# A change to a kernel

A Trainium2 kernel in raw Bass. Each change is traced through the code before it is run; then its result is given, and at the end why.

## The inputs

From the reference program:

~~~python
D_MODEL = 1024
BATCH = 1
SEQ = 256
DEPTH = 1
D_MIX = D_MODEL
D_POOL = D_MIX // 2
D_ATTN = D_MIX - D_POOL
POOL_WINDOWS = (2, 4, 8, 16)
N_POOL_GROUPS = len(POOL_WINDOWS)
POOL_GROUP_DIM = D_POOL // N_POOL_GROUPS
HEAD_DIM = 64
N_HEADS = D_ATTN // HEAD_DIM
DILATION_PAIRS = ((128, 1), (512, 4), (2048, 16))
Q_BLOCK = 128
D_PROJ_IN = D_POOL + 3 * D_ATTN
D_FF = 2816
N_MOD = 9
EPS = 1e-6
DEPTH_2 = 2
N_MIXERS = 2
N_HEADS_2 = D_MODEL // HEAD_DIM
MIX_WIDTH = N_HEADS_2 * HEAD_DIM
N_KV_A = max(1, N_HEADS_2 // 8)
N_KV_B = max(1, N_HEADS_2 // 4)
WINDOW = 128
MOBA_BLOCK = 256
MOBA_TOPK = 3
MOBA_Q_CHUNK = 16
ROPE_THETA = 10000.0
NORM_EPS = 1e-5
NEG = -1e30
N_LAYERS_A = (DEPTH_2 + 1) // 2
N_LAYERS_B = DEPTH_2 // 2
IN_A = 2 * MIX_WIDTH + 2 * N_KV_A * HEAD_DIM
IN_B = 2 * MIX_WIDTH + 2 * N_KV_B * HEAD_DIM
_drawn_inputs = setup_inputs
def setup_inputs(seed=0):
    out = dict(first_inputs(seed))
    for name, value in second_inputs(seed + 1).items():
        if name != "x":
            out[name + "_2"] = value
    return out
def setup_inputs(seed=0):
    import zlib
    import numpy as np
    out = dict(_drawn_inputs(seed))
    spreads = {}
    factors = {'b_ada': 2.69,
     'g_ffn1': 7.367,
     'g_mix': 4.872,
     'pool_scale': 5.284,
     'g_ffn2': 7.279,
     'norm_g_2': 8.0,
     'sinks_a_2': 5.317,
     'final_g_2': 2.943}
    for name, (base, spread) in spreads.items():
        noise = np.random.default_rng([zlib.crc32(name.encode()), seed]).standard_normal(out[name].shape)
        drawn = base * np.exp(spread * noise) if base else spread * noise
        out[name] = jnp.asarray(drawn.astype(out[name].dtype))
    for name, factor in factors.items():
        out[name] = (out[name] * factor).astype(out[name].dtype)
    return out
~~~

## The kernel

This version passes the check below. Parts that the changes do not touch are left out, as marked.

~~~python
from contextlib import ExitStack
import numpy as np
import concourse.bass as bass
from concourse import mybir
F32 = mybir.dt.float32
F32R = mybir.dt.float32r
ALU = mybir.AluOpType
ACT = mybir.ActivationFunctionType
AX_X = mybir.AxisListType.X
P = 128
S = 256
D = 1024
DC = D // P
F = 2816
UC = 256
UNIT = DC * UC
FB = F // UC
# ... lines 18 to 21 left out
SCALE = HD ** -0.5
MOD_UNITS = 9 * D // UC
MOD_START = 2 * D // UC
SW = 384
C_IDENT, C_ROT, C_DIST, C_MULT, C_WIN, C_CAUSAL = 0, 128, 256, 640, 1024, 1408
# ... lines 27 to 49 left out
        out[:, C_COUNT + 16 * g:C_COUNT + 16 * (g + 1)] = w / np.minimum(np.arange(16) + 1, w)
    return out
# ... lines 52 to 65 stand in the diff
            for i in range(1, 4):
                order += [f"Q{i}", f"TPV{i - 1}", "ROTQ", f"Z{i}", f"SC{i}"]
            order += ["OUTA", "TPV3", "OUTB", "OUT1", "OUT2", "OUT3"]
        for what in order:
# ... lines 70 to 72 left out
            if kind in ("U", "K", "V", "KV", "Q", "Z", "W"):
                st.update(job=True, p=p, first=p == first_job)
# ... lines 75 to 82 left out
                    u += 1
            elif kind in ("ROTK", "ROTQ"):
# ... lines 85 to 92 stand in the diff
                y += 2
            elif kind in ("OUTA", "OUTB", "OUT"):
                st["u"] = u
                st["first_y"] = first_y
                if kind != "OUTA":
# ... lines 98 to 101 left out
        for st, after in zip(steps, steps[1:]):
            st["next"] = after
        if name == "pool":
            u += 3 * FB
        plans[name] = steps
# ... lines 107 to 112 stand in the diff
def build(nc, x, c, w_ada, b_ada, g_ffn1, w1_gate, w1_up, w1_down, g_mix, w_in, w_pool, pool_scale, w_out,
          g_ffn2, w2_gate, w2_up, w2_down, g_final, norm_g_2, w_in_a_2, sinks_a_2, w_in_b_2, w_out_2,
          final_g_2, shape_consts, out):
    with ExitStack() as ctx:
        def sb(name, shape, dt=F32):
            return ctx.enter_context(nc.sbuf_tensor(name, shape, dt))
        def sem(name):
            return ctx.enter_context(nc.semaphore(name))
# ... lines 121 to 123 left out
        ada = sb("ada", [P, 2, DC, UC])
        macc = sb("macc", [P, 2, UC])
# ... lines 126 to 150 left out
        ones = sb("ones", [P, P])
# ... lines 152 to 155 left out
        cT = sb("cT", [P, DC])
# ... lines 157 to 170 left out
        acc = [ctx.enter_context(nc.psum_tensor(f"acc{i}", [P, 512], F32)) for i in range(4)]
        sc = [ctx.enter_context(nc.psum_tensor(f"sc{i}", [P, 512], F32)) for i in range(2)]
        tp0 = ctx.enter_context(nc.psum_tensor("tp0", [P, 512], F32))
        stat = ctx.enter_context(nc.psum_tensor("stat", [P, 512], F32))
# ... lines 175 to 178 left out
        mod0_ps, mod1_ps, mod2_ps = sc[1][:, 0:16], stat[:, S:S + 4], sc[0][:, 0:4]
        rope_c, rope_s = tn[:, 0:2], tn[:, 2:4]
        rowsA = kd[0:72, 0, 0:P]
        rowsB = kd[0:60, 1, 0:P]
# ... lines 183 to 190 left out
        c_mul = cT[:, :].unsqueeze(2).to_broadcast([P, DC, UC])
# ... lines 192 to 199 left out
        rows_in = sem("rows_in")
        x_in = sem("x_in")
        ada0_in = [sem(f"ada0_in{s}") for s in range(5)]
        ada_in = [sem(f"ada_in{s}") for s in range(2)]
        set_done = sem("set_done")
        rows_t = sem("rows_t")
        gains_done = sem("gains_done")
# ... lines 207 to 212 stand in the diff
        res_done = sem("res_done")
        sq_done = sem("sq_done")
# ... lines 215 to 233 left out
        sm_read = sem("sm_read")
# ... lines 235 to 259 left out
        w_ada_v = by_chunk(w_ada[0])
# ... lines 261 to 271 left out
        def head_place(mixer, local):
            kv = {"pool": local // 2, "window": local // 8, "causal": local // 4}[mixer]
            v = {"pool": local, "window": local // 8, "causal": local // 4}[mixer]
            return local % 2, kv, HD * v
        @block.sync
        def _(sp):
            def load_unit(u, view, add=0, reps=None):
                if u >= NS or reps is not None:
# ... lines 280 to 330 stand in the diff
                            continue
                        n = st["i"] if st["kind"] != "OUTB" else 0
                        if st["kind"] in ("OUTB", "OUT"):
                            load_unit(st["u"], out_w[name][:, :, n * UC:(n + 1) * UC])
                        else:
# ... lines 336 to 342 stand in the diff
                    sp.dma_start(sinks[:, :], sinks_a_2.to_broadcast([P, 16])).then_inc(late_in, 16)
            for j in range(4):
                sp.wait_ge(res_out, j + 1)
                sp.dma_start(out[0].rearrange("(b p) n -> p b n", p=P)[:, :, j * UC:(j + 1) * UC],
                             xo[:, :, j * UC:(j + 1) * UC]).then_inc(out_sent, 16)
            sp.wait_ge(out_sent, 64)
        @block.gpsimd
        def _(pool):
            steps = [0]
            def link(ins):
                steps[0] += 1
# ... lines 354 to 371 stand in the diff
                slope = 2.0 ** (-8.0 * (h + 1) / 8)
                link(nc.gpsimd.tensor_scalar(alibi[:, h % 2], consts[:, C_DIST:C_DIST + SW], -slope, None, ALU.mult))
                nc.gpsimd.tensor_tensor(alibi[:, h % 2], alibi[:, h % 2], consts[:, C_MULT:C_MULT + SW],
                                        ALU.add).then_inc(alibi_done, 1)
            def pooling(g):
                src = tmp[:, g]
                own = tmp[:, g, 8:8 + S]
                for i in range(g + 1):
                    to = pw[:, i % 2]
                    link(nc.gpsimd.tensor_tensor(to[:, 8:8 + S], src[:, 8:8 + S], src[:, 8 - 2 ** i:8 - 2 ** i + S],
                                                 ALU.add))
                    src = to
                win = src[:, 8:8 + S]
                link(nc.gpsimd.tensor_scalar(win, win, 1.0 / 2 ** (g + 1), None, ALU.mult))
                link(nc.gpsimd.tensor_tensor(win[:, 0:16], win[:, 0:16],
                                             consts[:, C_COUNT + 16 * g:C_COUNT + 16 * (g + 1)], ALU.mult))
# ... lines 388 to 393 stand in the diff
            pool.wait_ge(hlo_done, FB)
            link(nc.gpsimd.memset(tmp[:, :, 0:8], 0.0))
            for st in PLANS["pool"]:
                if st["kind"] == "U":
                    pool.wait_ge(job_out, st["p"] + 1)
                    pooling(2 * st["i"])
                    pooling(2 * st["i"] + 1)
# ... lines 401 to 410 stand in the diff
                if u >= UNITS:
                    return
                n = 16 * (u // NS + 1)
                act.wait_ge(landed[u % NS], n + 16 * reps if reps is not None else n)
                nc.scalar.activation(whi[:, u % NS], raw[:, u % NS], ACT.Copy).then_inc(hi_done, 1)
# ... lines 416 to 423 left out
            def deviation(k):
                act.wait_ge(ss_done, DC * (k + 1))
                eps = tiny[:, 0:1] if k <= 3 else tiny[:, 1:2]
                nc.scalar.activation(std[:, :], ss_ps, ACT.Sqrt, bias=eps, scale=1.0 / D).then_inc(std_done, 1)
            def norm_high(k):
                for m in range(DC):
# ... lines 430 to 435 stand in the diff
                pair = bank[:, :].rearrange("p (b n) -> p b n", b=2)
                kind, i, mixer = st["kind"], st["i"], st["mixer"]
                if kind == "U":
                    ins = nc.scalar.activation(tmp[:, 2 * i:2 * i + 2, 8:8 + S], pair, ACT.Copy)
                elif kind == "K":
                    to = kd[:, 2 * i:2 * i + 2] if mixer == "pool" else kraw[:, :, :]
                    ins = nc.scalar.activation(to, pair, ACT.Copy)
                elif kind == "V":
                    ins = nc.scalar.activation(vv[:, :, UC * i:UC * (i + 1)], pair, ACT.Copy)
                elif kind == "KV":
# ... lines 446 to 448 left out
                elif kind == "Q":
                    ins = nc.scalar.activation(qT[:, :, :] if mixer == "pool" else qraw[:, :, :], pair, ACT.Copy,
                                               scale=SCALE)
# ... lines 452 to 455 left out
                else:
                    if i:
                        act.wait_ge(ylo_done, st["y"])
                    for n in range(2):
                        ch = 48 + 2 * i + n
# ... lines 461 to 464 left out
                if kind == "W":
                    act.wait_ge(job_out, st["p"] + 1)
                    nc.scalar.activation(yhi[:, 2 * i:2 * i + 2], kraw[:, :, :], ACT.Copy).then_inc(yhi_done, 1)
                else:
                    high(st["u"] + NS)
            def duplicate(st):
                act.wait_ge(rope_done, st["r"] + 1)
                for half in range(2):
                    for src in range(2):
                        if st["mixer"] == "window":
                            to, of = kd[64 * half:64 * half + 64, src], kraw[64 * src:64 * src + 64, 0]
                        else:
                            to, of = kd[64 * half:64 * half + 64, src::2], kraw[64 * src:64 * src + 64, :]
# ... lines 478 to 491 left out
            def probabilities(st, n):
                h = st["h"] + n
                act.wait_ge(tp_done, h + 1)
                nc.scalar.activation(probT[:, h % 2], tp[h % 2][:, 0:SW], ACT.Copy).then_inc(pt_done, 1)
            def outputs(st, early):
# ... lines 497 to 499 left out
                for n in range(2):
# ... lines 501 to 503 left out
                    nc.scalar.activation(yhi[:, y_chunk(st, n)], og[:, g % 2], ACT.Copy).then_inc(yhi_done, 1)
            def mixer(name):
                before = None
                for st in PLANS[name]:
# ... lines 508 to 523 left out
                    elif st["kind"] in ("OUTB", "OUT"):
# ... lines 525 to 527 left out
                        else:
                            k = MIX_NORM[name] + 1
                            act.wait_ge(delta, DC * RESIDUAL[k] + 2 * j + 2)
                            if j == 0:
# ... lines 532 to 537 stand in the diff
                done = (FB * 3 - 1) * f
                def silu(i, reps=None):
                    add = reps if reps is not None else 0
                    if n0 + i > 0:
                        act.wait_ge(hid_done, n0 + i + add)
                    nc.scalar.activation(silu_g, sc[0][:, :].rearrange("p (b n) -> p b n", b=2),
                                         ACT.Silu).then_inc(silu_done, 1)
                def hidden_high(i, reps=None):
                    act.wait_ge(hid_done, n0 + i + 1 + (reps if reps is not None else 0))
                    nc.scalar.activation(hhi[:, :, :], hidden, ACT.Copy).then_inc(hhi_done, 1)
# ... lines 548 to 553 left out
                with act.Fori(0, FB - 1) as j:
                    u = base + 2
# ... lines 556 to 561 left out
                    hidden_high(1, reps=j)
                    high(u + 5, reps=j)
# ... lines 564 to 580 stand in the diff
            high(2)
            ffn(0)
# ... lines 583 to 605 left out
            nc.scalar.activation(fst[:, 1], fst[:, 0], ACT.Sqrt, bias=tiny[:, 1:2], scale=1.0 / D).then_inc(fstd_done, 1)
        @block.vector
        def _(dve):
# ... lines 609 to 613 left out
            def low(u, reps=None):
                if u >= UNITS:
                    return
                dve.wait_ge(hi_done, u + 1 + (3 * reps if reps is not None else 0))
                nc.vector.tensor_tensor(wlo[:, u % NS], raw[:, u % NS], whi[:, u % NS].bitcast(F32),
                                        ALU.subtract).then_inc(lo_done, 1)
            def residual(k, chunks=range(DC)):
                for m in chunks:
# ... lines 622 to 626 left out
                    else:
                        gate = mod[:, 40 + m:41 + m] if k == 2 else gate_h[:, k // 2, m:m + 1]
# ... lines 629 to 631 left out
            def normalise(k):
                dve.wait_ge(std_done, k + 1)
                link(nc.vector.reciprocal(rstd[:, :], std[:, :]))
                for m in range(DC + 1):
                    if m < DC:
                        if k == 3:
                            nc.vector.scalar_tensor_tensor(out=hT[:, m], in0=hT[:, m], scalar=norm_gain(k, m),
                                                           in1=rstd[:, :], op0=ALU.mult,
                                                           op1=ALU.mult).then_inc(res_done, 1)
# ... lines 641 to 643 left out
                        nc.vector.scalar_tensor_tensor(out=tn[:, m % 4], in0=hT[:, m], scalar=norm_gain(k, m),
                                                       in1=rstd[:, :], op0=ALU.mult, op1=ALU.mult).then_inc(t_done, 1)
                    if m > 0 and k != 3:
                        n = m - 1
                        dve.wait_ge(nhi_done, DC * tnum[k] + n + 1)
                        nc.vector.scalar_tensor_tensor(out=nlo[:, n], in0=tn[:, n % 4], scalar=norm_shift(k, n),
# ... lines 650 to 666 stand in the diff
                return nc.vector.scalar_tensor_tensor(
                    out=coefA[:, k], in0=mod[:, 24 * k + 8:24 * k + 16], scalar=1.0,
                    in1=gainT[:, gain_col[k]:gain_col[k] + 8], op0=ALU.add, op1=ALU.mult)
            def job(st):
# ... lines 671 to 675 left out
                elif st["kind"] == "Q" and st["next"]["kind"] in ("TPV", "ROTK") or st["kind"] == "Z":
# ... lines 677 to 679 left out
            def rope(st):
# ... lines 681 to 684 left out
                if one:
                    src, ps = kraw[:, 0], rot_ps[:, 0:S]
                    a, b, to, co, si = rope_c[:, 0], rope_s[:, 0], kraw[:, 0], cos1, sin1
                else:
                    src = kraw[:, :, :] if st["kind"] == "ROTK" else qraw[:, :, :]
                    ps = rot_ps[:, :].rearrange("p (b n) -> p b n", b=2)
                    a, b, co, si = rope_c, rope_s, cos2, sin2
                    to = kraw[:, :, :] if st["kind"] == "ROTK" else qT[:, :, :]
                nc.vector.tensor_tensor(a, src, co, ALU.mult).then_inc(dve_step, 1)
# ... lines 694 to 696 left out
                nc.vector.tensor_tensor(to, a, b, ALU.add).then_inc(rope_done, 1)
            def masked_max(st, n):
# ... lines 699 to 704 left out
                else:
                    at = C_WIN if st["mixer"] == "window" else C_CAUSAL
# ... lines 707 to 711 left out
                ins.then_inc(sm_read, 1)
                dve.wait_ge(sm_read, h + 1)
                if st["mixer"] == "window":
                    head = st["local"] + n
                    nc.vector.tensor_scalar(nm[:, s], mx[:, s], sinks[:, head:head + 1], -1.0, ALU.max,
                                            ALU.mult).then_inc(nm_done, 1)
                else:
                    nc.vector.tensor_scalar(nm[:, s], mx[:, s], -1.0, None, ALU.mult).then_inc(nm_done, 1)
# ... lines 720 to 730 left out
            def outputs(st):
                for n in range(2):
# ... lines 733 to 742 left out
                    ch = y_chunk(st, n)
# ... lines 744 to 746 left out
            def mixer(name):
                before, query = None, None
                for st in PLANS[name]:
# ... lines 750 to 771 left out
                    elif kind == "TPV":
# ... lines 773 to 775 left out
                    elif kind in ("OUTB", "OUT"):
                        if name != "causal":
                            residual(MIX_NORM[name] + 1, range(2 * st["i"], 2 * st["i"] + 2))
# ... lines 779 to 784 stand in the diff
            def gate(st):
                dve.wait_ge(job_out, st["p"] + 1)
                pair = acc[st["p"] % 2][:, :].rearrange("p (b n) -> p b n", b=2)
                nc.vector.scalar_tensor_tensor(out=sz[:, :, :], in0=sz[:, :, :], scalar=1.0, in1=pair, op0=ALU.add,
                                               op1=ALU.mult).then_inc(z_done, 1)
            def ffn(f):
                base, n0 = FFN_UNIT[f], FB * f
                done = (FB * 3 - 1) * f
                up_ps = sc[1][:, :].rearrange("p (b n) -> p b n", b=2)
                def hidden_product(i, reps=None):
                    add = reps if reps is not None else 0
                    dve.wait_ge(silu_done, n0 + i + 1 + add)
                    if n0 + i > 0:
                        dve.wait_ge(hlo_done, n0 + i + add)
                    nc.vector.tensor_tensor(hidden, silu_g, up_ps, ALU.mult).then_inc(hid_done, 1)
                def hidden_low(i, reps=None):
                    dve.wait_ge(hhi_done, n0 + i + 1 + (reps if reps is not None else 0))
                    nc.vector.tensor_tensor(hlo[:, :, :], hidden, hhi[:, :, :].bitcast(F32),
                                            ALU.subtract).then_inc(hlo_done, 1)
                low(base + 3)
                dve.wait_ge(ffn_used, done + 2)
# ... lines 806 to 813 stand in the diff
                    dve.wait_ge(ffn_used, 3 * j + (done + 4))
                    hidden_product(1, reps=j)
                    low(u + 4, reps=j)
# ... lines 817 to 831 stand in the diff
                low(base + 3 * FB + 2)
            nc.vector.memset(tiny[:, 0:1], EPS1)
# ... lines 834 to 837 left out
            nc.vector.tensor_copy(gainT[:, :], sc[0][:, 128:188]).then_inc(gains_done, 1)
            dve.wait_ge(c_done, 1)
# ... lines 840 to 845 stand in the diff
            link(coefficient(0))
# ... lines 847 to 853 left out
            dve.wait_ge(mod_done, 32)
# ... lines 855 to 864 left out
            nc.vector.tensor_reduce(fst[:, 0], fss[:, :, :], AX_X, ALU.add).then_inc(fsum_done, 1)
# ... lines 866 to 874 left out
        def _(pe):
            mm = nc.tensor.matmul
            def split_product(to, stat_hi, stat_lo, mov_hi, mov_lo, first, last):
                mm(to, stat_hi, mov_hi, start=first, stop=False, skip_group_check=True)
                mm(to, stat_hi, mov_lo, start=False, stop=False, skip_group_check=True)
                return mm(to, stat_lo, mov_hi, start=False, stop=last, skip_group_check=True)
            def sum_squares(k, m):
# ... lines 882 to 890 stand in the diff
                hi, lo = rows8(whi, slot), rows8(wlo, slot)
                order = [(m, ch) for m in chunks for ch in range(DC)]
                if k is not None:
                    order = [(m, ch) for ch in range(DC) for m in chunks]
                for m, ch in order:
                    if k is not None and m == 0:
                        pe.wait_ge(nlo_done, DC * tnum[k] + ch + 1)
                    at = slice(m * P, (m + 1) * P)
                    ins = split_product(bank[:, m * S:(m + 1) * S], hi[:, ch, at], lo[:, ch, at],
                                        nhi[:, ch], nlo[:, ch], ch == 0 and (k is None or m == 0), ch == DC - 1)
                return ins
            def project_rows(bank, slot, col, width, at0):
                hi, lo = rows8(whi, slot), rows8(wlo, slot)
                for b in range(2):
                    for ch in range(DC):
                        tok = slice(b * P, (b + 1) * P)
                        to = bank[:, at0 + b * width:at0 + (b + 1) * width]
# ... lines 908 to 948 left out
            def rotate(st):
# ... lines 950 to 954 left out
                if st["kind"] == "ROTK" and st["mixer"] == "window":
                    mm(rot_ps[:, 0:S], rotation, kraw[:, 0], start=True, stop=True).then_inc(rot_done, 1)
                else:
                    src = kraw if st["kind"] == "ROTK" else qraw
                    mm(rot_ps[:, :], rotation, src[:, :, :].rearrange("p b n -> p (b n)"), start=True,
                       stop=True).then_inc(rot_done, 1)
# ... lines 961 to 967 stand in the diff
                for n in heads:
                    h = st["h"] + n
                    half, kv, _ = head_place(st["mixer"], st["local"] + n)
                    if h >= 2:
                        pe.wait_ge(sm_read, h - 1)
                    part = slice(64 * half, 64 * half + 64)
                    mm(sc[h % 2][:, 0:P], qT[part, n // 2, 0:P], kd[part, kv, 0:P], start=True, stop=True)
                    mm(sc[h % 2][:, P:SW], qT[part, n // 2, P:S], kd[part, kv, :], start=True,
# ... lines 976 to 984 left out
            def values(st, n):
                h, g = st["h"] + n, st["g"] + n // 2
                half, _, col = head_place(st["mixer"], st["local"] + n)
# ... lines 988 to 991 left out
                to = o_ps[n // 2]
# ... lines 993 to 1008 left out
            def y_ready(st, ch):
                pe.wait_ge(ylo_done, st["first_y"] + (ch // 2 + 1 if ch < 4 else ch - 1)
                           if st["mixer"] == "pool" else st["first_y"] + ch + 1)
            def out_product(st, j, m, chunks, first, last):
                hi, lo = rows8(whi, st["u"] % NS), rows8(wlo, st["u"] % NS)
                at = slice(m * P, (m + 1) * P)
# ... lines 1015 to 1020 left out
            def out_rows(st, j, b, chunks, last):
                hi, lo = rows8(whi, st["u"] % NS), rows8(wlo, st["u"] % NS)
                tok = slice(b * P, (b + 1) * P)
                to = acc[j][:, b * S:(b + 1) * S]
# ... lines 1025 to 1032 left out
            def residual_rows(j):
                for b in range(2):
                    for n in range(2):
                        at = b * S + n * P
# ... lines 1037 to 1079 left out
            def mixer(name):
                before = None
                for st in PLANS[name]:
# ... lines 1083 to 1085 left out
                    elif kind in ("ROTK", "ROTQ"):
                        rotate(st)
                    elif kind == "SC":
                        scores(st, (2, 3) if before["kind"] == "Z" else range(4))
                    elif kind == "TPV":
                        attend(st, before["kind"] == "Q")
# ... lines 1092 to 1097 stand in the diff
            def ffn(f):
                base, n0, k = FFN_UNIT[f], FB * f, FFN_NORM[f]
                def gate(u, i, reps=None, norm=None):
                    add = reps if reps is not None else 0
                    pe.wait_ge(lo_done, u + 1 + 3 * add)
                    if n0 + i > 0:
                        pe.wait_ge(silu_done, n0 + i + add)
                    project(sc[0], u % NS, norm).then_inc(ffn_used, 1)
                def up(u, i, reps=None):
                    add = reps if reps is not None else 0
                    pe.wait_ge(lo_done, u + 1 + 3 * add)
                    if n0 + i > 0:
                        pe.wait_ge(hid_done, n0 + i + add)
                    project(sc[1], u % NS).then_inc(ffn_used, 1)
                def down(u, i, reps=None):
                    add = reps if reps is not None else 0
                    hi, lo = rows2(whi, u % NS), rows2(wlo, u % NS)
                    pe.wait_ge(lo_done, u + 1 + 3 * add)
                    pe.wait_ge(hlo_done, n0 + i + 1 + add)
                    for m in range(DC):
                        for n in range(2):
                            at = slice(m * P, (m + 1) * P)
                            ins = split_product(acc[m // 2][:, (m % 2) * S:(m % 2 + 1) * S], hi[:, n, at], lo[:, n, at],
                                                hhi[:, n], hlo[:, n], False, False)
                        yield m, ins
                gate(base, 0, norm=k)
# ... lines 1124 to 1129 stand in the diff
                    for m, ins in down(base + 4, 0, reps=j):
# ... lines 1131 to 1143 stand in the diff
                sum_squares(k + 1, DC - 2)
                sum_squares(k + 1, DC - 1)
            pe.wait_ge(consts_in, 16)
            pe.wait_ge(rows_in, 128)
            nc.tensor.transpose(sc[0][:, 0:72], rowsA, ident[0:72, 0:72]).then_inc(rows_t, 1)
            nc.tensor.transpose(sc[0][:, 128:188], rowsB, ident[0:60, 0:60]).then_inc(rows_t, 1)
            pe.wait_ge(x_in, 16)
            for m in range(DC):
                for b in range(2):
                    at = (m % 2) * S + b * P
# ... lines 1154 to 1168 stand in the diff
            pe.wait_ge(tables_in, 16)
            mixer("pool")
# ... lines 1171 to 1186 left out
        for st in PLANS[name]:
# ... lines 1188 to 1210 left out
~~~

## The check

Each version is built for the chip and then run in the instruction-level simulator with its race detector on. The run must end, and the outputs must be finite and agree with the reference within bounds. A version can fail by a data race, a semaphore race, a deadlock, NaN or inf, wrong values, a read of memory that it has not written, or a refusal by the build. The simulator fills memory that was never written with NaN and refuses most reads of bytes that still belong to an earlier tile.

## Change 1, to the kernel above

~~~diff
--- before.py
+++ after.py
@@ -52,14 +52,15 @@
 MIX_NORM = {"pool": 1, "window": 4, "causal": 5}
 def mixer_plan():
     u, p, r, h, g, y, z = 3 * FB, 0, 0, 0, 0, 0, 0
+    mods = MOD_START
     plans = {}
     for name in ("pool", "window", "causal"):
         steps = []
         first_job, first_head, first_pair, first_y, first_rot = p, h, g, y, r
         if name == "pool":
-            order = ["U0", "U1", "MOD28", "K0", "K1", "V0", "V1", "Q0", "SC0",
-                     "W0", "W1", "MAC30", "MAC31", "Q1", "TPV0", "SC1",
-                     "OUTA", "TPV1", "OUTB", "MOD30", "MAC32", "MAC33", "OUT1", "OUT2", "MOD32", "OUT3"]
+            order = ["U0", "MAC20", "U1", "K0", "MOD20", "MAC22", "K1", "V0", "MOD22", "MAC24", "V1", "Q0",
+                     "SC0", "MOD24", "MAC26", "W0", "W1", "MOD26", "Q1", "TPV0", "SC1", "MAC28",
+                     "OUTA", "TPV1", "OUTB", "MOD28", "OUT1", "MAC30", "OUT2", "MOD30", "OUT3"]
         else:
             order = ["KV0", "Q0"] if name == "window" else ["K0", "V0", "Q0"]
             order += ["ROTK", "ROTQ", "Z0", "SC0"]
@@ -85,8 +86,11 @@
                 st.update(r=r, p=p - 1 if kind == "ROTQ" else first_job)
                 r += 1
             elif kind == "SC":
-                st.update(h=h, local=h - first_head, rots=r)
+                st.update(h=h, local=h - first_head, rots=r, mods=mods)
                 h += 4
+            elif kind == "MOD":
+                st["h"] = h
+                mods = i + 2
             elif kind == "TPV":
                 st.update(h=first_head + 4 * i, g=g, y=y, local=4 * i)
                 g += 2
@@ -107,6 +111,15 @@
     assert u == 3 * FB + 12 + 3 * FB + 13 + 14
     return plans, u
 PLANS, UNITS = mixer_plan()
+ADA_SLOT = {a: 1 if 9 <= a < 20 else a % 2 for a in range(MOD_START, MOD_UNITS)}
+def ada_landings(a):
+    return 16 * sum(ADA_SLOT[n] == ADA_SLOT[a] for n in range(MOD_START, a + 1))
+def by_act(a):
+    return a % 3 != 2 if a < MOD_START else 20 <= a < 32 and a % 2 == 1
+def products(a, act):
+    return sum(by_act(n) == act for n in range(a + 1))
+def slot_before(a):
+    return max([n for n in range(MOD_START, a) if ADA_SLOT[n] == ADA_SLOT[a]], default=-1) + 1
 FFN_UNIT = (0, 3 * FB + 12)
 FFN_NORM = (0, 2)
 RESIDUAL = {1: 0, 2: 1, 3: 2, 5: 3}
@@ -207,6 +220,7 @@
         c_done = sem("c_done")
         x_t = sem("x_t")
         prod_done = sem("prod_done")
+        aprod_done = sem("aprod_done")
         macc_done = sem("macc_done")
         mod_cols = sem("mod_cols")
         mod_done = sem("mod_done")
@@ -280,51 +294,62 @@
                     sp.wait_ge(lo_done, u - NS + 1 + (3 * reps if reps is not None else 0))
                 sp.dma_start(raw[:, u % NS, :].rearrange("p (c n) -> p c n", c=view.shape[1]),
                              view).then_inc(landed[u % NS], 16)
-            def load_ada(a, col, reps=None):
-                if a >= 10 or reps is not None:
-                    sp.wait_ge(macc_done, a - 9 + (2 * reps if reps is not None else 0))
-                sp.dma_start(ada[:, a % 2], w_ada_v[:, :, bass.ds(col, UC)]).then_inc(ada_in[a % 2], 16)
+            def load_ada(a, reps=None):
+                col = a * UC if reps is None else reps * UC + a * UC
+                if slot_before(a):
+                    sp.wait_ge(macc_done, slot_before(a) + (reps if reps is not None else 0))
+                sp.dma_start(ada[:, ADA_SLOT[a]], w_ada_v[:, :, bass.ds(col, UC)]).then_inc(ada_in[ADA_SLOT[a]], 16)
+            sp.dma_start(rowsB[52:60, :], c.rearrange("a (k p) -> (a k) p", p=P)).then_inc(rows_in, 16)
+            sp.dma_start(rowsB[0:8, :], g_ffn1.rearrange("a (k p) -> (a k) p", p=P)).then_inc(rows_in, 16)
             sp.dma_start(consts[:, 0:P], shape_consts[:, 0:P]).then_inc(consts_in, 16)
             sp.dma_start(rowsA, b_ada.rearrange("a (k p) -> (a k) p", p=P)).then_inc(rows_in, 16)
             sp.dma_start(xo[:, :, :], x[0].rearrange("(b p) n -> p b n", p=P)).then_inc(x_in, 16)
             for a in range(MOD_START):
                 if a >= 5:
-                    sp.wait_ge(mod_cols, a - 4)
+                    sp.wait_ge(macc_done, a - 4)
                 sp.dma_start(start_slots[a % 5], w_ada_v[:, :, a * UC:(a + 1) * UC]).then_inc(ada0_in[a % 5], 16)
-                if a == 5:
-                    sp.wait_ge(mod_cols, 4)
+                if a == 6:
+                    sp.wait_ge(macc_done, 4)
                     load_unit(0, ffn_w[0][0][:, :, 0:UC])
-            sp.wait_ge(mod_cols, 5)
+            sp.wait_ge(macc_done, 5)
             load_unit(1, ffn_w[0][1][:, :, 0:UC])
-            sp.wait_ge(mod_cols, MOD_START)
+            sp.wait_ge(macc_done, 6)
+            load_ada(8)
+            sp.wait_ge(macc_done, MOD_START)
             for f in range(2):
                 base = FFN_UNIT[f]
                 gate, up, down = ffn_w[f]
                 if f == 1:
                     load_unit(base, gate[:, :, 0:UC])
                     load_unit(base + 1, up[:, :, 0:UC])
+                    load_ada(32)
+                    load_ada(33)
                 first = f == 0
                 if first:
                     sp.dma_start(rows8(raw, 2), gate[:, :, UC:2 * UC]).then_inc(landed[2], 16)
+                    load_ada(9)
                     load_unit(3, up[:, :, UC:2 * UC])
                     load_unit(4, down[:, 0:2, :])
-                    load_ada(8, 8 * UC)
-                    load_ada(9, 9 * UC)
                     sp.dma_start(consts[:, P:C_END], shape_consts[:, P:C_END]).then_inc(tables_in, 16)
-                with sp.Fori(1 if first else 0, FB - 1) as j:
-                    u = base + 2
-                    load_unit(u, gate[:, :, bass.ds(j * UC + UC, UC)], reps=j)
-                    load_unit(u + 1, up[:, :, bass.ds(j * UC + UC, UC)], reps=j)
-                    load_unit(u + 2, down[:, bass.ds(j * 2, 2), :], reps=j)
-                    if first:
-                        load_ada(8, j * 2 * UC + 8 * UC, reps=j)
-                        load_ada(9, j * 2 * UC + 9 * UC, reps=j)
+                for start, end in ((1, FB - 1),) if first else ((0, 2), (2, FB - 1)):
+                    with sp.Fori(start, end) as j:
+                        u = base + 2
+                        load_unit(u, gate[:, :, bass.ds(j * UC + UC, UC)], reps=j)
+                        load_unit(u + 1, up[:, :, bass.ds(j * UC + UC, UC)], reps=j)
+                        load_unit(u + 2, down[:, bass.ds(j * 2, 2), :], reps=j)
+                        if first:
+                            load_ada(10, reps=j - 1)
+                    if end == 2:
+                        load_ada(34)
+                        load_ada(35)
+                if first:
+                    load_ada(19)
                 load_unit(base + 32, down[:, 2 * (FB - 1):2 * FB, :])
                 if first:
-                    load_ada(28, 28 * UC)
-                    load_ada(29, 29 * UC)
+                    load_ada(20)
                     sp.dma_start(wpool[:, :, :], w_pool[0].rearrange("g c d -> c g d")).then_inc(wpool_in, 16)
-                    ada_after = {3 * FB + 2: (30, 31), 3 * FB + 9: (32, 33), 3 * FB + 11: (34, 35)}
+                    ada_after = {3 * FB + 1: (21,), 3 * FB + 4: (22, 23), 3 * FB + 6: (24, 25), 3 * FB + 8: (26, 27),
+                                 3 * FB + 10: (28, 29), 3 * FB + 11: (30, 31)}
                 for name in ("pool",) if first else ("window", "causal"):
                     for st in PLANS[name]:
                         if "u" not in st or st["kind"] == "OUTA":
@@ -336,7 +361,7 @@
                             at = first_col[name][st["kind"]] + n * UC
                             load_unit(st["u"], in_w[name][:, :, at:at + UC])
                         for a in ada_after.get(st["u"], ()):
-                            load_ada(a, a * UC)
+                            load_ada(a)
                 if first:
                     sp.dma_start(fgain[:, :], final_g_2.rearrange("(a n) -> a n", a=1).to_broadcast([P, D])
                                  ).then_inc(late_in, 16)
@@ -354,18 +379,22 @@
                 ins.then_inc(pool_step, 1)
                 pool.wait_ge(pool_step, steps[0])
             def product(a, reps=None):
-                n = 16 * ((a - MOD_START) // 2 + 1)
-                pool.wait_ge(ada_in[a % 2], n + 16 * reps if reps is not None else n)
-                nc.gpsimd.tensor_tensor(ada[:, a % 2], ada[:, a % 2], c_mul, ALU.mult).then_inc(prod_done, 1)
+                to = ada[:, ADA_SLOT[a]]
+                pool.wait_ge(ada_in[ADA_SLOT[a]], ada_landings(a) + (16 * reps if reps is not None else 0))
+                nc.gpsimd.tensor_tensor(to, to, c_mul, ALU.mult).then_inc(prod_done, 1)
             nc.gpsimd.memset(ones[:, :], 1.0).then_inc(set_done, 1)
             nc.gpsimd.memset(zero_r[:, :].bitcast(F32), 0.0).then_inc(set_done, 1)
             nc.gpsimd.memset(pw[:, :, :], 0.0).then_inc(set_done, 1)
             pool.wait_ge(c_done, 1)
+            for a in range(MOD_START):
+                if not by_act(a):
+                    pool.wait_ge(ada0_in[a % 5], 16 * (a // 5 + 1))
+                    nc.gpsimd.tensor_tensor(start_slots[a % 5], start_slots[a % 5], c_mul,
+                                            ALU.mult).then_inc(prod_done, 1)
             product(8)
             product(9)
             with pool.Fori(0, FB - 1) as j:
                 product(10, reps=j)
-                product(11, reps=j)
             def bias(h):
                 if h >= 2:
                     pool.wait_ge(sm_read, h - 1)
@@ -388,6 +417,7 @@
                 ins = nc.gpsimd.tensor_tensor(own, win, own, ALU.subtract)
                 ins.then_inc(pooled, 1)
                 pool.wait_ge(pooled, g + 1)
+            product(20)
             pool.wait_ge(tables_in, 16)
             bias(0)
             bias(1)
@@ -401,10 +431,10 @@
                 elif st["kind"] == "SC":
                     for h in range(max(2, 4 * st["i"]), 4 * st["i"] + 4):
                         bias(h)
-                elif st["kind"] == "MAC":
+                elif st["kind"] == "MAC" and st["i"] > 20:
                     product(st["i"])
-            product(34)
-            product(35)
+            for a in range(32, MOD_UNITS):
+                product(a)
         @block.scalar
         def _(act):
             def high(u, reps=None, by=None):
@@ -430,6 +460,16 @@
                     act.wait_ge(t_done, DC * tnum[k] + m + 1)
                     nc.scalar.activation(nhi[:, m], tn[:, m % 4], ACT.Identity,
                                          bias=norm_shift(k, m)).then_inc(nhi_done, 1)
+            def product(a):
+                if a < MOD_START:
+                    to = start_slots[a % 5]
+                    act.wait_ge(ada0_in[a % 5], 16 * (a // 5 + 1))
+                else:
+                    to = ada[:, ADA_SLOT[a]]
+                    act.wait_ge(ada_in[ADA_SLOT[a]], ada_landings(a))
+                for ch in range(DC):
+                    ins = nc.scalar.activation(to[:, ch], to[:, ch], ACT.Copy, scale=cT[:, ch:ch + 1])
+                ins.then_inc(aprod_done, 1)
             def job(st):
                 act.wait_ge(job_done, st["p"] + 1)
                 bank = acc[st["p"] % 2]
@@ -532,6 +572,8 @@
                                 load_sqrt(k)
                             squares(k, range(2 * j, 2 * j + 2))
                         high(st["u"] + NS)
+                    elif st["kind"] == "MAC":
+                        product(st["i"] + 1)
                     before = st
             def ffn(f):
                 base, n0 = FFN_UNIT[f], FB * f
@@ -564,17 +606,23 @@
                 load_sqrt(FFN_NORM[f] + 1)
                 squares(FFN_NORM[f] + 1)
                 high(base + 3 * FB + 2)
-            act.dma_start(rowsB[52:60, :], c.rearrange("a (k p) -> (a k) p", p=P)).then_inc(rows_in, 16)
-            for at, g in ((0, g_ffn1), (8, g_mix), (16, g_ffn2), (32, norm_g_2), (48, pool_scale)):
+            for at, g in ((8, g_mix), (16, g_ffn2), (32, norm_g_2), (48, pool_scale)):
                 rows = g.rearrange("a (k p) -> (a k) p", p=P)
                 act.dma_start(rowsB[at:at + rows.shape[0], :], rows).then_inc(rows_in, 16)
             act.dma_start(rowsB[24:32, :], g_final.rearrange("(k p) -> k p", p=P)).then_inc(rows_in, 16)
             act.wait_ge(gains_done, 2)
             nc.scalar.activation(cT[:, :], gainT[:, 52:60], ACT.Silu).then_inc(c_done, 1)
             act.wait_ge(set_done, 4)
+            act.wait_ge(c_done, 1)
             load_sqrt(0)
+            product(0)
+            product(1)
             squares(0)
+            product(3)
             deviation(0)
+            product(4)
+            product(6)
+            product(7)
             high(0)
             norm_high(0)
             high(1)
@@ -650,17 +698,20 @@
                                                        in1=nhi[:, n].bitcast(F32), op0=ALU.add,
                                                        op1=ALU.subtract).then_inc(nlo_done, 1)
             def reduce_products(a, reps=None):
-                n = a - MOD_START + 1
-                dve.wait_ge(prod_done, n + (2 * reps if reps is not None else 0))
-                dve.wait_ge(mod_cols, a - 1 + (2 * reps if reps is not None else 0))
-                nc.vector.tensor_reduce(macc[:, a % 2], ada[:, a % 2].rearrange("p c n -> p n c"), AX_X,
+                add = reps if reps is not None else 0
+                dve.wait_ge(aprod_done if by_act(a) else prod_done, products(a, by_act(a)) + add)
+                slot = a % 2 if a < MOD_START else ADA_SLOT[a]
+                last = max([n for n in range(a) if (n % 2 if n < MOD_START else ADA_SLOT[n]) == slot], default=-1)
+                if last >= 0:
+                    dve.wait_ge(mod_cols, last + 1 + add)
+                src = start_slots[a % 5] if a < MOD_START else ada[:, slot]
+                nc.vector.tensor_reduce(macc[:, slot], src.rearrange("p c n -> p n c"), AX_X,
                                         ALU.add).then_inc(macc_done, 1)
             def mod_out(a, count=2, reps=None):
                 n = 2 * count
-                add = 2 * reps if reps is not None else 0
-                dve.wait_ge(mod_cols, a + count + add)
-                ps = mod0_ps if a == 0 else mod2_ps if 28 <= a < 34 else mod1_ps
-                at = 2 * a if reps is None else reps * 4 + 2 * a
+                dve.wait_ge(mod_cols, a + count + (reps if reps is not None else 0))
+                ps = mod0_ps if a == 0 else (mod2_ps if 20 <= a < 32 or a == 34 else mod1_ps)[:, 0:n]
+                at = 2 * a if reps is None else reps * 2 + 2 * a
                 nc.vector.tensor_tensor(mod[:, bass.ds(at, n)], ps, biasT[:, bass.ds(at, n)],
                                         ALU.add).then_inc(mod_done, count)
             def coefficient(k):
@@ -779,6 +830,7 @@
                         low(st["u"] + NS)
                     elif kind == "MAC":
                         reduce_products(st["i"])
+                        reduce_products(st["i"] + 1)
                     elif kind == "MOD":
                         mod_out(st["i"])
                     before = st
@@ -806,8 +858,14 @@
                 hidden_product(0)
                 low(base + 4)
                 hidden_low(0)
-                reduce_products(34 if f else 8)
-                reduce_products(35 if f else 9)
+                if f == 0:
+                    reduce_products(8)
+                    reduce_products(9)
+                    mod_out(8, 1)
+                else:
+                    reduce_products(32)
+                    reduce_products(33)
+                    mod_out(32)
                 with dve.Fori(0, FB - 1) as j:
                     u = base + 2
                     low(u + 3, reps=j)
@@ -817,15 +875,17 @@
                     hidden_low(1, reps=j)
                     low(u + 5, reps=j)
                     if f == 0:
-                        mod_out(8, reps=j)
+                        mod_out(9, 1, reps=j)
                         reduce_products(10, reps=j)
-                        reduce_products(11, reps=j)
                 if f == 1:
+                    reduce_products(34)
+                    reduce_products(35)
                     mod_out(34)
                     dve.wait_ge(mod_done, MOD_UNITS)
                     link(nc.vector.tensor_scalar(gate_h[:, 1], mod[:, 64:72], 0.5, None, ALU.mult))
                 else:
-                    dve.wait_ge(mod_done, 28)
+                    mod_out(19, 1)
+                    dve.wait_ge(mod_done, 20)
                     nc.vector.tensor_scalar(gate_h[:, 0], mod[:, 16:24], 0.5, None, ALU.mult)
                     link(coefficient(1))
                 residual(FFN_NORM[f] + 1)
@@ -840,6 +900,8 @@
             for m in range(DC):
                 dve.wait_ge(x_t, 2 * (m // 2) + 2)
                 nc.vector.tensor_copy(hT[:, m], acc[m // 2][:, (m % 2) * S:(m % 2 + 1) * S]).then_inc(res_done, 1)
+            for a in range(MOD_START):
+                reduce_products(a)
             low(0)
             mod_out(0, MOD_START)
             dve.wait_ge(mod_done, MOD_START)
@@ -882,9 +944,10 @@
                 pe.wait_ge(sq_done, DC * k + m + 1)
                 mm(ss_ps, ones[:, :], sq[:, m % 4], start=(m == 0), stop=(m == DC - 1)).then_inc(ss_done, 1)
             def mod_sum(a, to, reps=None):
-                pe.wait_ge(macc_done, a - MOD_START + 1 + (2 * reps if reps is not None else 0))
+                pe.wait_ge(macc_done, a + 1 + (reps if reps is not None else 0))
+                slot = a % 2 if a < MOD_START else ADA_SLOT[a]
                 for n in range(2):
-                    ins = mm(to[:, n:n + 1], macc[:, a % 2, n * P:(n + 1) * P], ones[:, 0:1],
+                    ins = mm(to[:, n:n + 1], macc[:, slot, n * P:(n + 1) * P], ones[:, 0:1],
                              start=True, stop=True)
                 ins.then_inc(mod_cols, 1)
             def project(bank, slot, k=None, chunks=(0, 1)):
@@ -961,7 +1024,7 @@
             def scores(st, heads):
                 if st["mixer"] == "pool":
                     pe.wait_ge(job_out, st["jobs"])
-                    pe.wait_ge(mod_done, 30)
+                    pe.wait_ge(mod_done, st["mods"])
                 else:
                     pe.wait_ge(rope_done, st["rots"])
                     pe.wait_ge(kd_done, 1 if st["mixer"] == "window" else 2)
@@ -1092,6 +1155,8 @@
                     elif kind in ("OUTA", "OUTB", "OUT"):
                         out_step(st)
                     elif kind == "MOD":
+                        if st["h"]:
+                            pe.wait_ge(sm_read, st["h"])
                         mod_sum(st["i"], mod2_ps[:, 0:2])
                         mod_sum(st["i"] + 1, mod2_ps[:, 2:4])
                     before = st
@@ -1124,6 +1189,11 @@
                 up(base + 1, 0)
                 for bank in acc:
                     mm(bank[:, :], zero_r[:, 0:P], zero_r[:, :], start=True, stop=False, skip_group_check=True)
+                if f == 0:
+                    mod_sum(8, mod1_ps[:, 0:2])
+                else:
+                    mod_sum(32, mod1_ps[:, 0:2])
+                    mod_sum(33, mod1_ps[:, 2:4])
                 with pe.Fori(0, FB - 1) as j:
                     gate(base + 2, 1, reps=j)
                     up(base + 3, 1, reps=j)
@@ -1131,13 +1201,16 @@
                         if m == DC - 1:
                             ins.then_inc(ffn_used, 1)
                     if f == 0:
-                        mod_sum(8, mod1_ps[:, 0:2], reps=j)
-                        mod_sum(9, mod1_ps[:, 2:4], reps=j)
-                if f == 1:
-                    mod_sum(34, mod1_ps[:, 0:2])
-                    mod_sum(35, mod1_ps[:, 2:4])
+                        pe.wait_ge(mod_done, 9 + j)
+                        mod_sum(9, mod1_ps[:, 0:2], reps=j)
+                if f == 0:
+                    pe.wait_ge(mod_done, 19)
+                    mod_sum(19, mod1_ps[:, 0:2])
                 for m, ins in down(base + 32, FB - 1):
                     ins.then_inc(delta, 1)
+                    if f == 1 and m == 1:
+                        mod_sum(34, mod2_ps[:, 0:2])
+                        mod_sum(35, mod2_ps[:, 2:4])
                     if m >= 3 and m % 2:
                         sum_squares(k + 1, m - 3)
                         sum_squares(k + 1, m - 2)
@@ -1154,15 +1227,9 @@
                     ins = nc.tensor.transpose(acc[m // 2][:, at:at + P], xo[:, b, m * P:(m + 1) * P], ident)
                 ins.then_inc(x_t, 1)
             pe.wait_ge(set_done, 4)
-            pe.wait_ge(c_done, 1)
             for a in range(MOD_START):
-                pe.wait_ge(ada0_in[a % 5], 16 * (a // 5 + 1))
-                for n in range(2):
-                    for ch in range(DC):
-                        ins = mm(mod0_ps[:, 2 * a + n:2 * a + n + 1], start_slots[a % 5][:, ch, n * P:(n + 1) * P],
-                                 cT[:, ch:ch + 1], start=(ch == 0), stop=(ch == DC - 1))
-                ins.then_inc(mod_cols, 1)
-                if a == 3:
+                mod_sum(a, mod0_ps[:, 2 * a:2 * a + 2])
+                if a == 1:
                     for m in range(DC):
                         sum_squares(0, m)
             ffn(0)
~~~

### Trace

1. Hunks in order.
- Plan: new pool order of MAC/MOD steps, `mods` on SC, `h` on MOD.
- Helpers `ADA_SLOT`, `ada_landings`, `by_act`, `products`, `slot_before`; new semaphore `aprod_done`.
- SP: start loads wait on `macc_done`; `c` and `g_ffn1` rows move to SP; ada loads are re-slotted and spread.
- Pool: products for start units 2 and 5, 8 to 20, even 22 to 30, 32 to 35.
- ACT: `product` for the remaining start units and odd 21 to 31.
- DVE: `reduce_products` for every unit, single-unit `mod_out` in ffn 0, 32 to 35 in ffn 1.
- PE: `mod_sum` from `macc` for all units, a wait in `scores`, waits before MOD, and 34/35 into `mod2_ps` (bank `sc[0]`).

2. Row loads. PE waits `rows_in, 128`, so eight loads are needed. SP now gives three (`c`, `g_ffn1`, `rowsA`) and ACT gives four plus `g_final`. That is eight.

3. Product counts. ACT issues 0,1,3,4,6,7 and then 21,23,…,31. Pool issues 2,5,8,9,10..19,20,22,…,30,32..35. Both rise in `a`, so `products(a, act)` is the rank. For a=2 the Pool rank is 1; a=10+j gives 5+j; a=32 gives 21. For a=21 the ACT rank is 7. Each semaphore has one incrementing engine.

4. Start phase: is there a cycle? ACT runs product(0), product(1), `squares(0)`, product(3), `deviation(0)`, then 4, 6, 7. PE needs macc_done 2 before its a==1 sum_squares block; both products precede squares. DVE has copied hT before its reduces. reduce(2) waits mod_cols 1 and reduce(3) waits mod_cols 2, both given before the sum_squares block. product(3) follows squares, which that block feeds. SP loads a=5 after macc_done 1, a=6 after 2 and a=7 after 3. Unit 0 waits macc_done 4, which needs only products 0 to 3. Everything advances.

5. Start slots. Their map is in left-out lines. The earlier code loads raw 0 after unit 3 and raw 1 after unit 4, so slots 3 and 4 are those. `load_ada(8)` after `macc_done, 6` is safe if slot 0 (unit 5's) is `ada[:, 0]`; units 6 and 7 occupy the other two. The printed lines do not show this, and it stays a residual risk.

6. ACT operands. `activation(to[:, ch], ..., ACT.Copy, scale=cT[:, ch:ch + 1])` is an SBUF pointer scale of [128,1]; the Trainium skill's ScalarE page allows per-partition scale operands. cT is written by ACT itself, and `act.wait_ge(c_done, 1)` was added before the reads. The eight activations carry one increment, on the last. The PSUM page calls ScalarE's queue strict FIFO, with updates firing on completion, so the last increment follows the earlier pieces.

7. macc and PSUM at the start. `macc` slot 0 takes 0,2,4,6,8; reduce(8) waits mod_cols 7. Slot 1: reduce(9) waits 8. Each `mod_sum` is a single start/stop matmul per column, so clearing the bits of `sc[1]` costs no partial sum. DVE reads all 16 columns after mod_cols 8. The first `up` into `sc[1]` waits lo_done 2, and low(1) is not among the printed lines before `mod_out`; the placement of that low is unchanged.

8. ffn 0 loop. NS must be 3, because the static slots advance three units a trip. Before the loop DVE reduces 8 and 9, and mod_out(8,1) makes mod_done 9.
- Trip 0: PE waits mod_done 9 and macc_done 10, giving mod_cols 10; DVE waits 10, writes columns 18:20, mod_done 10; reduce(10) waits mod_cols 10, macc_done 11.
- Trip 5: PE waits mod_done 14 and macc_done 15; DVE writes 28:30 and reduces unit 15.
- Trip 9: mod_cols 19, mod_done 19, reduce(19), macc_done 20.
- Then `mod_sum(19)` and `mod_out(19, 1)` give mod_done 20. coefficient(1) needs columns 32:40, units 16 to 19, and gate_h needs units 8 to 11: covered.

9. SP in that loop. Trip j=1 loads ada 10 after macc_done 10; j=9 loads 18 after 18; then 19 waits 19. Landings are 32+16j for unit 10+j. DVE trip 9 needs unit 32, loaded after ada 19, which needs reduce(18) from trip 8. No cycle appears.

10. The pool plan carries the highest risk. Units: U0=33, U1=34, K0=35, K1=36, V0=37, V1=38, Q0=39, Q1=40, OUTB=41, OUT1..3=42..44. ACT takes `high(u+3)` inside each of the jobs U0 to Q0.
- U0 wants unit 36, behind ada 21 (macc_done 20): ready.
- MAC20's product(21) has landed; DVE reaches macc_done 22.
- K0 wants 38, behind ada 22/23 (macc_done 21, 22): MAC20 precedes.
- V0 wants 40, behind 24/25 (23, 24): MAC22 precedes.
- Q0 wants 42, behind 26/27 (25, 26): MAC24 precedes.
- OUTB wants 44, behind 28/29 (27, 28): MAC26 precedes.
- OUT1 wants 45, behind 30/31 (29, 30): MAC28 precedes.
- OUT3 wants 47, behind 32/33 (31, 32): MAC30 precedes.
Each odd ACT product also finds its landing: 25 is queued after 39, 27 after 41, 29 after 43, 31 after 44.

11. Bank `sc[0]` in the pool plan. MOD22's matmul waits macc_done 23, whose reduce follows mod_out(20) in the DVE queue; MOD26 and MOD30 have the same cover. MOD24 and MOD28 follow SC steps that waited for mod_done 24 and 28. SC0 has `mods` 24 and SC1 has 28. MOD24/26 wait sm_read 4, and MOD28/30 wait 8, the semaphore that `scores` itself uses for reuse. DVE reaches the score steps before those MODs, so no cycle shows; the body of its SC branch is left out.

12. Does the pool residual read `mod[:, 40 + m:41 + m]` unordered, now that the ffn wait is only 20? Units 20 to 23 are finished at mod_done 24, which PE waits for before SC0. The delta that gates the residual comes from PE later, so the order is transitive. Norm 2 columns end at unit 31, covered by `mod_done, 32`.

13. ffn 1. reduce(32) waits mod_cols 31, ada 32/33 are loaded before the loop, and 34/35 wait macc_done 33/34, reached before DVE's loop. PE's mod_sum(34) writes `sc[0]` after down waited for the last hlo_done, so the last silu read is over. It needs macc_done 35 and 36, which DVE gives before waiting for delta. sum_squares at m=3 needs the residual, which follows mod_out(34). mod_done reaches 36.

14. `before` and `next` neighbours: Q1 still precedes TPV0, OUTA still precedes TPV1, and SC0 still follows Q0. Left-out branches that test others cannot be checked.

15. Weighing: no fault is found. The riskiest new access is ACT scaling ada slot 1 in place for the odd units while SP refills it. It is closed by `sp.wait_ge(macc_done, slot_before(a) + ...)` and the landing wait. What remains is the unseen slot map. The forecast is a pass.

Verdict before the run: it passes the check (chance of passing: 83 in 100).

### Result

The version passed the check.

## Why change 1 passed

A near version deadlocked:

~~~text
DeadlockException: Deadlock detected!
simulate(): machine quiescent with 9 timeline(s) still parked — deadlock:
  Core 0: DVE waits for ACT, ACT waits for SP, SP waits for DVE.
  The program has branches, so an instruction said to be still to come may never run.
  Core 0: DVE is stuck at I-1459 (TensorTensor, kernel.py:668): hi_done (Sem103) is 33 and must be >= 34. ACT I-588 (Activation, kernel.py:447) adds 1 on each pass of its loop, and ACT is stuck in that loop at I-595; 45 more instructions would add to it.
[cut]
~~~

From that version to this one:

~~~diff
--- before.py
+++ after.py
@@ -59,8 +59,7 @@
         first_job, first_head, first_pair, first_y, first_rot = p, h, g, y, r
         if name == "pool":
-            order = ["U0", "U1", "K0", "MAC20", "K1", "V0", "MOD20", "V1", "MAC22", "Q0", "SC0",
-                     "W0", "W1", "MOD22", "MAC24", "Q1", "TPV0", "SC1",
-                     "OUTA", "TPV1", "OUTB", "MOD24", "MAC26", "OUT1", "MOD26", "MAC28", "OUT2",
-                     "MOD28", "MAC30", "OUT3", "MOD30"]
+            order = ["U0", "MAC20", "U1", "K0", "MOD20", "MAC22", "K1", "V0", "MOD22", "MAC24", "V1", "Q0",
+                     "SC0", "MOD24", "MAC26", "W0", "W1", "MOD26", "Q1", "TPV0", "SC1", "MAC28",
+                     "OUTA", "TPV1", "OUTB", "MOD28", "OUT1", "MAC30", "OUT2", "MOD30", "OUT3"]
         else:
             order = ["KV0", "Q0"] if name == "window" else ["K0", "V0", "Q0"]
@@ -349,7 +348,6 @@
                 if first:
                     load_ada(20)
-                    load_ada(21)
                     sp.dma_start(wpool[:, :, :], w_pool[0].rearrange("g c d -> c g d")).then_inc(wpool_in, 16)
-                    ada_after = {3 * FB + 5: (22, 23), 3 * FB + 8: (24, 25), 3 * FB + 9: (26, 27),
+                    ada_after = {3 * FB + 1: (21,), 3 * FB + 4: (22, 23), 3 * FB + 6: (24, 25), 3 * FB + 8: (26, 27),
                                  3 * FB + 10: (28, 29), 3 * FB + 11: (30, 31)}
                 for name in ("pool",) if first else ("window", "causal"):
@@ -398,5 +396,4 @@
             with pool.Fori(0, FB - 1) as j:
                 product(10, reps=j)
-            product(20)
             def bias(h):
                 if h >= 2:
@@ -421,4 +418,5 @@
                 ins.then_inc(pooled, 1)
                 pool.wait_ge(pooled, g + 1)
+            product(20)
             pool.wait_ge(tables_in, 16)
             bias(0)
~~~

The tight place is the end of `ffn(0)`. In its last trip (j = 9) DVE runs `low` for units 32, 33 and 34, and only then `reduce_products(10, reps=j)` for unit 19, which makes `macc_done` 20. `load_ada(21)` reuses slot 1, last used by unit 19, so SP waits for `macc_done` 20. SP must therefore issue weight units 33 and 34 first. The entry `3 * FB + 1: (21,)` does this: ada 21 is queued after unit 34. Those two loads need only `lo_done` 31 and 32, reached by the end of trip 8.

The near version called `load_ada(21)` straight after `load_ada(20)`, ahead of unit 33. Its message fits. DVE needs `hi_done` 34, which is `low(33)`; ACT has given 33 and likely waits for unit 33 to land; SP is likely at `load_ada(21)`, waiting for the DVE reduce behind that `low`. The message names the engine cycle but not the SP instruction. `load_ada(20)` may stay early: its slot was last used by unit 8, so it waits only for `macc_done` 9. The deciding rule comes from the code: its waits and each engine's program order. The message confirms the cycle.

On a chip. No chip run of this version is shown, and a pass in the simulator leaves that open.

The trace in hindsight. The forecast was right. Step 10 comes nearest to the deciding place: ada 21 stands ahead of unit 36 and needs `macc_done` 20, correctly called ready. Step 9 counted only "unit 32" for DVE's last trip. That is true but incomplete, since units 33 and 34 are needed there too before the reduce of unit 19, and the trace never tested that ada 21 comes after them. Step 15 put the main risk on overwriting slot 1; the near failure was SP queue order instead. Steps 5, 7, 11 and 14 leaned on left-out lines (slot map, `low(1)`, score branch, neighbour tests); the pass settles these for the simulator only.

To carry over. When an in-order load queue gains a load that waits for a slot to be freed, list every later load on that queue that the freeing engine needs before it reaches the freeing instruction. Include prefetches made in the last trip of a loop.
